# Two alternating buffer pairs for the split FFN hidden tile that feeds the down projection, and the handshake between the down matmuls and their adds

A Trainium2 kernel in raw Bass, reviewed for correctness before it was run.

## The reference

~~~python
import math
import jax, jax.numpy as jnp
from jax import lax
import numpy as np
D_MODEL = 1024
BATCH = 1
SEQ = 1024
DEPTH = 2
HEAD_DIM = 64
A_HEADS = D_MODEL // 4 // HEAD_DIM
A_WIDTH = A_HEADS * HEAD_DIM
B_HEADS = D_MODEL // 2 // (2 * HEAD_DIM)
B_QK = B_HEADS * 2 * HEAD_DIM
B_V = B_HEADS * 2 * HEAD_DIM
C_WIDTH = D_MODEL // 4
MIX_WIDTH = A_WIDTH + B_V + C_WIDTH
IN_COLS = 3 * A_WIDTH + 2 * B_QK + B_V + 3 * C_WIDTH
SPLITS = (A_WIDTH, 2 * A_WIDTH, 3 * A_WIDTH,
          3 * A_WIDTH + B_QK, 3 * A_WIDTH + 2 * B_QK, 3 * A_WIDTH + 2 * B_QK + B_V,
          3 * A_WIDTH + 2 * B_QK + B_V + C_WIDTH, 3 * A_WIDTH + 2 * B_QK + B_V + 2 * C_WIDTH)
DILATED_PATTERNS = ((128, 1), (512, 4), (2048, 16))
Q_BLOCK = 128
CONV_WIDTH = 3
D_FF = ((8 * D_MODEL // 3 + 127) // 128) * 128
ROPE_THETA = 500000.0
ROPE_FRACTION = 4
NORM_EPS = 1e-6
SUBLN_EPS = 1e-5
kernel_name = "hybrid_dilated_diffattn_shortconv_block"
def rms_norm(x, g, eps=NORM_EPS):
    xf = x.astype(jnp.float32)
    y = xf * lax.rsqrt(jnp.mean(xf * xf, axis=-1, keepdims=True) + eps)
    return (y * g.astype(jnp.float32)).astype(x.dtype)
def partial_rope(x, pos):
    e = x.shape[-1]
    r = e // ROPE_FRACTION
    half = r // 2
    inv = ROPE_THETA ** (-(jnp.arange(half, dtype=jnp.float32) * 2.0 / r))
    ang = pos.astype(jnp.float32)[..., None] * inv
    cos = jnp.cos(ang)[:, :, None, :]
    sin = jnp.sin(ang)[:, :, None, :]
    xr = x[..., :r].astype(jnp.float32)
    x1, x2 = xr[..., :half], xr[..., half:]
    rot = jnp.concatenate([x1 * cos - x2 * sin, x1 * sin + x2 * cos], axis=-1).astype(x.dtype)
    return jnp.concatenate([rot, x[..., r:]], axis=-1)
def causal_dwconv(x, w):
    c = x.shape[-1]
    return lax.conv_general_dilated(
        x, w.astype(x.dtype)[:, None, :], window_strides=(1,),
        padding=[(CONV_WIDTH - 1, 0)], dimension_numbers=('NWC', 'WIO', 'NWC'),
        feature_group_count=c)
def dilated_window_branch(q, k, v, window, dilation):
    b, s, h, e = q.shape
    steps = window // dilation
    L = s // dilation
    nblk = -(-L // steps)
    Lp = nblk * steps
    def to_blocks(t):
        t = t.reshape(b, L, dilation, h, t.shape[-1]).transpose(0, 2, 3, 1, 4)
        t = jnp.pad(t, ((0, 0), (0, 0), (0, 0), (0, Lp - L), (0, 0)))
        return t.reshape(b, dilation, h, nblk, steps, t.shape[-1])
    def with_prev(t):
        prev = jnp.pad(t, ((0, 0), (0, 0), (0, 0), (1, 0), (0, 0), (0, 0)))[:, :, :, :-1]
        return jnp.concatenate([prev, t], axis=4)
    qb = to_blocks(q)
    kc = with_prev(to_blocks(k))
    vc = with_prev(to_blocks(v))
    sc = jnp.einsum('brhnqe,brhnke->brhnqk', qb, kc, preferred_element_type=jnp.float32)
    qi = jnp.arange(steps)[:, None]
    kj = jnp.arange(2 * steps)[None, :]
    dist = qi + steps - kj
    key_idx = jnp.arange(nblk)[:, None, None] * steps + kj - steps
    valid = (dist >= 0) & (dist <= steps) & (key_idx >= 0)
    sc = jnp.where(valid, sc, -jnp.inf)
    m = jnp.max(sc, axis=-1, keepdims=True)
    p = jnp.exp(sc - m)
    l = jnp.sum(p, axis=-1, keepdims=True)
    o = jnp.einsum('brhnqk,brhnke->brhnqe', p, vc) / l
    def from_blocks(t):
        f = t.shape[-1]
        t = t.reshape(b, dilation, h, Lp, f)[:, :, :, :L]
        return t.transpose(0, 3, 1, 2, 4).reshape(b, s, h, f)
    return from_blocks(o), from_blocks(m), from_blocks(l)
def dilated_mixture_attention(q, k, v):
    outs = [dilated_window_branch(q, k, v, w, d) for (w, d) in DILATED_PATTERNS]
    m_all = outs[0][1]
    for _, m_i, _ in outs[1:]:
        m_all = jnp.maximum(m_all, m_i)
    num = 0.0
    den = 0.0
    for o_i, m_i, l_i in outs:
        w_i = l_i * jnp.exp(m_i - m_all)
        num = num + w_i * o_i
        den = den + w_i
    return num / den
def differential_attention(q1, q2, k1, k2, v, lam):
    b, s, h, e = q1.shape
    nqb = s // Q_BLOCK
    kpos = jnp.arange(s)
    def blocks(t):
        return t.reshape(b, nqb, Q_BLOCK, h, t.shape[-1]).transpose(1, 0, 2, 3, 4)
    def one_block(args):
        q1b, q2b, i = args
        qpos = i * Q_BLOCK + jnp.arange(Q_BLOCK)
        causal = kpos[None, :] <= qpos[:, None]
        def attn(qb, kk):
            sc = jnp.einsum('bqhe,bkhe->bhqk', qb, kk, preferred_element_type=jnp.float32)
            return jax.nn.softmax(jnp.where(causal, sc, -jnp.inf), axis=-1)
        a = attn(q1b, k1) - lam * attn(q2b, k2)
        return jnp.einsum('bhqk,bkhe->bqhe', a, v)
    o = lax.map(one_block, (blocks(q1), blocks(q2), jnp.arange(nqb)))
    return o.transpose(1, 0, 2, 3, 4).reshape(b, s, h, v.shape[-1])
def hybrid_mixer(h, pos, w_in, lq1, lk1, lq2, lk2, subln_g, conv_w, w_out, layer_idx):
    b, s, _ = h.shape
    proj = h @ w_in
    aq, ak, av, bq, bk, bv, cb, cc, ch = jnp.split(proj, SPLITS, axis=-1)
    scale = HEAD_DIM ** -0.5
    aq = partial_rope(aq.reshape(b, s, A_HEADS, HEAD_DIM), pos) * scale
    ak = partial_rope(ak.reshape(b, s, A_HEADS, HEAD_DIM), pos)
    av = av.reshape(b, s, A_HEADS, HEAD_DIM)
    o_a = dilated_mixture_attention(aq, ak, av).astype(h.dtype).reshape(b, s, A_WIDTH)
    bq = bq.reshape(b, s, B_HEADS, 2, HEAD_DIM)
    bk = bk.reshape(b, s, B_HEADS, 2, HEAD_DIM)
    q1 = partial_rope(bq[:, :, :, 0], pos) * scale
    q2 = partial_rope(bq[:, :, :, 1], pos) * scale
    k1 = partial_rope(bk[:, :, :, 0], pos)
    k2 = partial_rope(bk[:, :, :, 1], pos)
    bv = bv.reshape(b, s, B_HEADS, 2 * HEAD_DIM)
    lam_init = 0.8 - 0.6 * math.exp(-0.3 * layer_idx)
    lam = (jnp.exp(jnp.sum(lq1.astype(jnp.float32) * lk1.astype(jnp.float32)))
           - jnp.exp(jnp.sum(lq2.astype(jnp.float32) * lk2.astype(jnp.float32))) + lam_init)
    o_b = differential_attention(q1, q2, k1, k2, bv, lam)
    o_b = rms_norm(o_b, subln_g, SUBLN_EPS) * (1.0 - lam_init)
    o_b = o_b.astype(h.dtype).reshape(b, s, B_V)
    o_c = cb * causal_dwconv(cc * ch, conv_w)
    return jnp.concatenate([o_a, o_b, o_c], axis=-1) @ w_out
def conv_glu_ffn(h, w_up, conv_w, w_down):
    gu = h @ w_up
    g, u = jnp.split(gu, 2, axis=-1)
    g = causal_dwconv(g, conv_w)
    return (jax.nn.silu(g) * u) @ w_down
def setup_inputs(seed: int = 0) -> dict:
    key = jax.random.key(seed)
    ks = jax.random.split(key, 16)
    def nrm(k, shape, scale):
        return jax.random.normal(k, shape, jnp.float32) * scale
    return {
        "x": nrm(ks[0], (BATCH, SEQ, D_MODEL), 1.0),
        "positions": jnp.tile(jnp.arange(SEQ, dtype=jnp.int32)[None, :], (BATCH, 1)),
        "norm_mix_g": 1.0 + nrm(ks[1], (DEPTH, D_MODEL), 0.05),
        "w_in": nrm(ks[2], (DEPTH, D_MODEL, IN_COLS), D_MODEL ** -0.5),
        "lambda_q1": nrm(ks[3], (DEPTH, HEAD_DIM), 0.1),
        "lambda_k1": nrm(ks[4], (DEPTH, HEAD_DIM), 0.1),
        "lambda_q2": nrm(ks[5], (DEPTH, HEAD_DIM), 0.1),
        "lambda_k2": nrm(ks[6], (DEPTH, HEAD_DIM), 0.1),
        "subln_g": 1.0 + nrm(ks[7], (DEPTH, 2 * HEAD_DIM), 0.05),
        "conv_mix_w": nrm(ks[8], (DEPTH, CONV_WIDTH, C_WIDTH), CONV_WIDTH ** -0.5),
        "w_out": nrm(ks[9], (DEPTH, MIX_WIDTH, D_MODEL), MIX_WIDTH ** -0.5),
        "norm_ffn_g": 1.0 + nrm(ks[10], (DEPTH, D_MODEL), 0.05),
        "w_up": nrm(ks[11], (DEPTH, D_MODEL, 2 * D_FF), D_MODEL ** -0.5),
        "conv_ffn_w": nrm(ks[12], (DEPTH, CONV_WIDTH, D_FF), CONV_WIDTH ** -0.5),
        "w_down": nrm(ks[13], (DEPTH, D_FF, D_MODEL), D_FF ** -0.5),
        "final_g": 1.0 + nrm(ks[14], (D_MODEL,), 0.05),
    }
def reference(x, positions, norm_mix_g, w_in, lambda_q1, lambda_k1, lambda_q2, lambda_k2,
              subln_g, conv_mix_w, w_out, norm_ffn_g, w_up, conv_ffn_w, w_down, final_g):
    h = x
    for layer in range(DEPTH):
        hn = rms_norm(h, norm_mix_g[layer])
        h = h + hybrid_mixer(hn, positions, w_in[layer], lambda_q1[layer], lambda_k1[layer],
                             lambda_q2[layer], lambda_k2[layer], subln_g[layer],
                             conv_mix_w[layer], w_out[layer], layer)
        hn = rms_norm(h, norm_ffn_g[layer])
        h = h + conv_glu_ffn(hn, w_up[layer], conv_ffn_w[layer], w_down[layer])
    return rms_norm(h, final_g)
_drawn_inputs = setup_inputs
def setup_inputs(seed=0):
    import zlib
    import numpy as np
    out = dict(_drawn_inputs(seed))
    spreads = {}
    factors = {}
    for name, (base, spread) in spreads.items():
        noise = np.random.default_rng([zlib.crc32(name.encode()), seed]).standard_normal(out[name].shape)
        drawn = base * np.exp(spread * noise) if base else spread * noise
        out[name] = __import__('jax').numpy.asarray(drawn.astype(out[name].dtype))
    for name, factor in factors.items():
        out[name] = (out[name] * factor).astype(out[name].dtype)
    return out
~~~

## The kernel before

This version failed with a data race:

~~~text
RaceCondition: Single-core race (core 0)
WRITE(q_split) without proper synchronization with prior op READ(q_split) which is PE instruction #5604, but this WRITE is only synchronized with PE instructions through #5589.
Prior Instruction I-8958 :  PE Matmult out=[dt.float32@ps_set+3072:[[4096, 128], [1, 512]]] in=[dt.float32r@q_split_set:[[2048, 128], [1, 512]], dt.float32r@w_lo_set+1280:[[2048, 128], [1, 128]]] start_tensor_calc=False stop_tensor_calc=True tile_size=(128, 128) tile_position=(0, 0) 
Current Instruction I-16766 : ACT Activation wait:S[value_ready]>=22 out=[dt.float32r@q_split_set:[[2048, 128], [1, 1024]]] in=[dt.float32@k_next_set:[[1024, 128], [1, 1024]], 0, 1, 0] func=ActivationFunctionType.Copy  update:S[hi_ready]++1
~~~

Parts that the change does not touch are left out, as marked.

~~~python
import math
from contextlib import ExitStack
import numpy as np
import concourse.bass as bass
import concourse.mybir as mybir
P = 128
D_MODEL = 1024
SEQ = 1024
DEPTH = 2
HEAD_DIM = 64
A_UNITS = D_MODEL // 4 // P
B_UNITS = D_MODEL // 2 // P
C_UNITS = D_MODEL // 4 // P
D_FF = ((8 * D_MODEL // 3 + 127) // 128) * 128
F_TILES = D_FF // P
KT = D_MODEL // P
QB = SEQ // P
HALF = 512
TAPS = 3
DILATED = ((128, 1), (512, 4), (2048, 16))
ROPE_DIMS = HEAD_DIM // 4
ROPE_THETA = 500000.0
CHUNKS = P // ROPE_DIMS
CHUNK = SEQ // CHUNKS
NORM_EPS, SUBLN_EPS = 1e-6, 1e-5
SCALE = HEAD_DIM ** -0.5
NEG = -1e30
MIX_UNITS = A_UNITS + B_UNITS + C_UNITS
ATTENDING = A_UNITS + B_UNITS
LAYER_TILES = 4 * MIX_UNITS + 3 * F_TILES
TILES = DEPTH * LAYER_TILES
W_SLOTS = 2
DOWN_PAIRS = 3
ADDS = (F_TILES + 1) * KT
OUT_BY_DVE, OUT_BY_POOL = (0, 1, 2, 3, 4), (5, 6, 7)
V_CONV_MIX = 0
V_CONV_FFN = V_CONV_MIX + TAPS * C_UNITS
V_NEG_LAM = V_CONV_FFN + TAPS * F_TILES
V_SUBLN_SCALED = V_NEG_LAM + 1
LAY = V_SUBLN_SCALED + 1
V_FFN_G, V_NEXT_G = LAY, LAY + KT
V_SUBLN = V_NEXT_G + KT
V_LAMBDA = V_SUBLN + 1
V_LAM_INIT = V_LAMBDA + 4
V_ONE_LESS = V_LAM_INIT + 1
NV = V_ONE_LESS + 1
TWO_PI = 2 * math.pi
TURN_A = 6.28125
TURN_B = float(np.float32(int((TWO_PI - TURN_A) * 2 ** 20) / 2 ** 20))
TURN_C = TWO_PI - TURN_A - TURN_B
ROUNDER = 1.5 * 2 ** 23
SIN_END = 3.1415925
C0, C1 = ATTENDING, ATTENDING + 1
Q, K, V = 0, 1, 2
GATED_B, GATED_C, GATED_H = 0, 1, 2
BEFORE = ((0, Q), (0, K), (0, V), (1, Q))
DURING = (((1, K), (1, V), (C0, GATED_C), (C0, GATED_H)),
# ... lines 58 to 61 left out
PROJECTIONS = BEFORE + tuple(t for unit in DURING for t in unit)
PROJECTED = 2 * len(PROJECTIONS)
PROJECTED_V = tuple(2 * (PROJECTIONS.index((u, V)) + 1) for u in range(ATTENDING))
FINAL = ATTENDING - 1
EARLY, OPENED = (0, 1, 2), (3, 4)
LATE = (5, 6, 7)
NARROW = "narrow"
OUT_TILES = EARLY + OPENED + (NARROW,) + LATE
OUT_ORDER = OPENED + EARLY + LATE
OUT_EARLY = 2 * len(EARLY)
OUT_HALVES = OUT_EARLY + 2 * KT
LAYER_HALVES = PROJECTED + OUT_HALVES + 4 * F_TILES
MIX_ORDER = (0, 1, 2, 3, 6, 4, 7)
SPLIT_BY_POOL, SPLIT_BY_ACT = (0, 1, 2), ((3, 6), (4, 7))
# ... lines 76 to 81 left out
def down_tile(f):
    return 4 * MIX_UNITS + 2 + 3 * f + (2 if f < F_TILES - 1 else 0)
def weight_plan():
    plan, halves, downs = [], 0, 0
    for layer in range(DEPTH):
# ... lines 87 to 89 left out
        for m in OUT_TILES:
            halves += OUT_EARLY if m == NARROW else 2
            plan.append((layer, NARROW if m == NARROW else "out", m, "halves", halves))
        for f in range(F_TILES):
            for up in range(2):
                halves += 2
# ... lines 96 to 99 left out
        downs += 2 * KT
        plan.append((layer, "tile", down_tile(F_TILES - 1), "downs", downs))
    return plan
class Seen:
# ... lines 104 to 108 left out
def build(nc, x_t, positions, stream, vectors, first_g, rope, identity, causal, dilation, out_t):
    f32, f32r, bf16, i32 = (mybir.dt.float32, mybir.dt.float32r, mybir.dt.bfloat16, mybir.dt.int32)
    ALU, ACT = mybir.AluOpType, mybir.ActivationFunctionType
    saved_h = nc.dram_tensor("saved_h", (D_MODEL, SEQ), f32, kind="Internal").ap()
    plan = weight_plan()
    ctx = ExitStack()
    with ctx:
        def sbuf(name, shape, dtype=f32):
            return ctx.enter_context(nc.sbuf_tensor(name, shape, dtype))
        def sem(name):
            return ctx.enter_context(nc.semaphore(name))
# ... lines 120 to 124 left out
        w_lo = sbuf("w_lo", [P, W_SLOTS, D_MODEL], f32r)
        q_split = sbuf("q_split", [P, 2, SEQ], f32r)
        k_twice = sbuf("k_twice", [P, 2, SEQ], f32r)
        k_lo = sbuf("k_lo", [P, 2, SEQ], f32r)
        v_cur = sbuf("v_cur", [P, QB, P])
        q_next, k_next = sbuf("q_next", [P, SEQ]), sbuf("k_next", [P, SEQ])
        v_next = sbuf("v_next", [P, SEQ])
        prob = sbuf("prob", [P, 2, 2, SEQ])
        heads = sbuf("heads", [P, QB, P])
        rstd_all = sbuf("rstd_all", [P, SEQ])
        padded = sbuf("padded", [P, TAPS - 1 + SEQ])
        cos_t, sin_t = sbuf("cos_t", [P, SEQ]), sbuf("sin_t", [P, SEQ])
        eye, ones = sbuf("eye", [P, P]), sbuf("ones", [P, P])
        causal_mask = sbuf("causal_mask", [P, SEQ], bf16)
        dilated_mask = sbuf("dilated_mask", [P, SEQ])
        vec = sbuf("vec", [P, DEPTH, NV])
        gain = sbuf("gain", [P, KT])
        neg_top = sbuf("neg_top", [P, 2, 2])
        total_share = sbuf("total_share", [P, 2, 2, 2])
        total, share = total_share[:, 0, :, :], total_share[:, 1, :, :]
        head_sums = sbuf("head_sums", [P, QB])
        factor = sbuf("factor", [P, 2])
        rs = sbuf("rs", [P, 3, QB])
        ps = ctx.enter_context(nc.psum_tensor("ps", [P, 8, HALF], f32))
        mix_hi, mix_lo = q_split[:, 0, :], q_split[:, 1, :]
        shuffled, gated_x, gated_b = h[:, 5, :], h[:, 4, :], h[:, 5, :]
        turn_by = heads[:, 5, 0:2]
        lam, lam_exp = heads[:, 6, 0:2 * DEPTH], heads[:, 7, 0:2 * DEPTH]
        place, angle, turns = (v_cur[:, n, :] for n in range(3))
        sine, cosine = heads[:, 0, :], heads[:, 1, :]
        squares = (q_next[:, :], k_next[:, :], v_next[:, :], v_cur[:, :, :].rearrange("p b d -> p (b d)"),
                   padded[:, TAPS - 1:], prob[:, 0, 1, :], prob[:, 1, 0, :], prob[:, 1, 1, :])
        diagonal = prob[:, 0, 0, :]
        turned_groups = (padded[:, TAPS - 1:TAPS - 1 + HALF], padded[:, TAPS - 1 + HALF:])
        low, high = slice(0, HEAD_DIM), slice(HEAD_DIM, P)
        halves_of_t = (slice(0, HALF), slice(HALF, SEQ))
        def bank(b, n=1):
            return ps[:, b:b + n, :].rearrange("p b t -> p (b t)")
        PROJ, SCORE, TURNED, HEAD = 0, 2, 6, 7
        DOWN = SCORE
        SPARE = SCORE + 2
        IDLE = (SCORE + 1, SCORE + 3)
        LAST_DOWN = (SCORE, SCORE + 1, TURNED, HEAD)
        SUMS = (HEAD, TURNED)
        OPEN_BANKS = {OPENED[0]: (PROJ, PROJ + 1), OPENED[1]: (SCORE, SCORE + 2)}
        def groups(i, dilated):
            return [(j, b, min(4, i + 1 - b)) for j in ((1, 0) if dilated else (0,)) for b in range(0, i + 1, 4)]
        def half_added(layer, m, t):
            return (layer + 1) * ADDS - (2 - t) * KT + m + 1
        def gain_of(layer, column, m):
            return vec[:, layer, column + m:column + m + 1]
        stage_full = [sem(f"stage_full{s}") for s in range(W_SLOTS)]
        stage_free = sem("stage_free")
        w_ready = sem("w_ready")
        pool_seq = sem("pool_seq")
        vectors_in, gain_in = sem("vectors_in"), sem("gain_in")
        eye_in, masks_in = sem("eye_in"), sem("masks_in")
        pos_in, tables_in = sem("pos_in"), sem("tables_in")
        x_in = [[sem(f"x_in{t}_{m}") for m in range(KT)] for t in range(2)]
        h_saved = [sem(f"h_saved{m}") for m in range(KT)]
        h_back = [sem(f"h_back{m}") for m in range(KT)]
# ... lines 186 to 189 left out
        half_done, evac_done = sem("half_done"), sem("evac_done")
        down_done, add_done = sem("down_done"), sem("add_done")
        squares_ready, pairs_ready = [sem(f"squares_ready{t}") for t in range(2)], sem("pairs_ready")
        partial_ready, sum_done = sem("partial_ready"), sem("sum_done")
# ... lines 194 to 203 left out
        final_hi, final_lo = sem("final_hi"), sem("final_lo")
        value_ready, hi_ready, mix_ready = sem("value_ready"), sem("hi_ready"), sem("mix_ready")
        gate_ready, gate_used = sem("gate_ready"), sem("gate_used")
        conv_ready, silu_done = sem("conv_ready"), sem("silu_done")
# ... lines 208 to 218 left out
        def _(sp):
# ... lines 220 to 255 left out
            for layer in range(DEPTH):
# ... lines 257 to 264 left out
                load_h(layer)
                for _ in range(len(OUT_TILES) - 2 + 3 * F_TILES):
                    load(n)
                    n += 1
# ... lines 269 to 278 left out
        def _(pool):
            seen = Seen()
            used = {"halves": half_done, "downs": down_done}
            tile = [0]
            def split():
# ... lines 284 to 292 left out
                pool.wait_ge(pool_seq, seen(pool_seq))
                pool.tensor_tensor(w_lo[:, s, wide], stage[:, s, wide], w_hi[:, s, wide].bitcast(f32), ALU.subtract)\
                    .then_inc(pool_seq, 1)
                pool.wait_ge(pool_seq, seen(pool_seq))
# ... lines 297 to 319 left out
            def split_mix(layer, m):
                pool.wait_ge(mix_kept, 2 * (layer * FINAL + m + 1))
                pool.tensor_copy(x_hi[:, m, :], h[:, m, :]).then_inc(pool_seq, 1)
                pool.wait_ge(pool_seq, seen(pool_seq))
                pool.tensor_tensor(x_lo[:, m, :], h[:, m, :], x_hi[:, m, :].bitcast(f32), ALU.subtract)\
                    .then_inc(mix_by_pool, 1)
            for layer in range(DEPTH):
# ... lines 327 to 341 left out
                sums_and_splits()
                for _ in range(3 * F_TILES - 2):
                    split()
            for t in range(2):
# ... lines 346 to 354 left out
        def _(pe):
# ... lines 356 to 377 left out
                s = ready(n)
                take_bank(b)
                for k in range(KT):
                    if spreading and k == KT // 2:
                        spread(1)
                    ended = three_pass(bank(b), s, slice(k * P, (k + 1) * P), x_hi[:, k, halves_of_t[t]],
                                       x_lo[:, k, halves_of_t[t]], k == 0, k == KT - 1)
                half_ends(b, ended)
            def project(spreading=False):
                n = next_tile()
                project_half(n, 0, PROJ, spreading)
                project_half(n, 1, PROJ + 1)
            def out_rows(n, t, b, units, start, stop):
                s = n % W_SLOTS
                for u in units:
                    ended = three_pass(bank(b), s, slice(u * P, (u + 1) * P), x_hi[:, u, halves_of_t[t]],
                                       x_lo[:, u, halves_of_t[t]], start and u == units[0], stop and u == units[-1])
                return ended
            def down():
                s = ready(next_tile())
                pe.wait_ge(mix_ready, seen(mix_ready))
                for m in range(KT):
                    pair = m % DOWN_PAIRS
                    if pair in pair_held:
                        pe.wait_ge(add_done, pair_held[pair] + 1)
                    for t in range(2):
                        ended = three_pass(bank(DOWN + 2 * pair + t), s, slice(m * P, (m + 1) * P),
                                           mix_hi[:, halves_of_t[t]], mix_lo[:, halves_of_t[t]], True, True)
                    ended.then_inc(down_done, 1)
                    pair_held[pair] = down_tiles[0]
                    down_tiles[0] += 1
            def last_down(layer):
                s = ready(next_tile())
                pe.wait_ge(mix_ready, seen(mix_ready))
                for n in range(2 * KT):
                    t, m = n // KT, n % KT
                    pe.wait_ge(add_done, half_added(layer, 0, 0) - 1 + max(0, n - len(LAST_DOWN) + 1))
                    three_pass(bank(LAST_DOWN[n % len(LAST_DOWN)]), s, slice(m * P, (m + 1) * P),
                               mix_hi[:, halves_of_t[t]], mix_lo[:, halves_of_t[t]], True, True).then_inc(down_done, 1)
            def sum_squares(t):
                pe.wait_ge(partial_ready, seen(partial_ready))
                for b in range(QB // 2):
                    block_of_t = slice(t * HALF + b * P, t * HALF + (b + 1) * P)
                    ended = pe.matmul(ps[:, SUMS[t], b:b + 1], squares[0][:, block_of_t], ones[:, 0:1],
                                      start=True, stop=True)
                ended.then_inc(sum_done, 1)
            def spread(t):
                pe.wait_ge(diag_ready, seen(diag_ready))
                pe.matmul(bank(SCORE + t), ones[:, :], diagonal[:, halves_of_t[t]], start=True, stop=True)\
                  .then_inc(spread_done, 1)
            def start_normed(order):
                tiles = (next_tile(), next_tile())
                for t in range(2):
                    take_bank(PROJ + t)
                    for n, first_bank in zip(tiles, (PROJ, SPARE)):
                        s = ready(n)
                        for k in order:
# ... lines 435 to 453 left out
            def scores(g, i):
                keys, queries = (i + 1) * P, slice(i * P, (i + 1) * P)
                for j in (1, 0):
                    if g:
                        pe.wait_ge(top_done, 2 * (g - 1) + 2 - j)
                    for n in range(0, keys, HALF):
                        wide = min(HALF, keys - n)
                        out = ps[:, SCORE + 2 * j + n // HALF, 0:wide]
                        pe.matmul(out, q_split[:, j, queries], k_twice[:, j, n:n + wide], start=True, stop=False)
                        ended = pe.matmul(out, q_split[:, j, queries], k_lo[:, j, n:n + wide], start=False, stop=True)
                    ended.then_inc(score_done, 1)
            def turn_group(g, i, dilated, layer, u, n):
# ... lines 466 to 501 left out
            def attention(layer):
                first_half = layer * LAYER_HALVES
                project(spreading=True)
                project()
                for u in range(ATTENDING):
# ... lines 507 to 512 left out
                    for i in range(QB):
# ... lines 514 to 526 left out
                        elif i >= 2:
# ... lines 528 to 533 left out
                            take_bank(PROJ + i % 2)
                            half_ends(PROJ + i % 2, out_rows(n, i % 2, PROJ + i % 2, MIX_ORDER, True, True))
                        if i == 0:
                            pe.wait_ge(v_kept, 2 * (layer * ATTENDING + u + 1))
# ... lines 538 to 550 left out
            def out_projection(layer):
                opened = [next_tile() for _ in OPENED]
                for n, m in zip(opened, OPENED):
                    ready(n)
                    for t, b in enumerate(OPEN_BANKS[m]):
                        if m == OPENED[0]:
                            take_bank(b)
                        else:
                            pe.wait_ge(top_done, 2 * (step_of(layer, FINAL, QB - 1) + 1))
                        out_rows(n, t, b, MIX_ORDER, True, False)
                    if m == OPENED[0]:
                        turn_heads(layer, FINAL)
                pe.wait_ge(final_lo, 2 * (layer + 1))
                for n, m in zip(opened, OPENED):
                    for t, b in enumerate(OPEN_BANKS[m]):
                        half_ends(b, out_rows(n, t, b, (FINAL,), False, True))
                banks = [b for m in OPENED for b in OPEN_BANKS[m]]
                s = ready(next_tile())
                for n, m in enumerate(EARLY):
                    for t in range(2):
                        b = banks[(2 * n + t) % 4]
                        take_bank(b)
                        half_ends(b, three_pass(bank(b), s, slice(m * P, (m + 1) * P), x_hi[:, FINAL, halves_of_t[t]],
                                                x_lo[:, FINAL, halves_of_t[t]], True, True))
                for m in LATE:
                    n = next_tile()
                    ready(n)
                    for t in range(2):
                        take_bank(PROJ + t)
                        half_ends(PROJ + t, out_rows(n, t, PROJ + t, tuple(range(MIX_UNITS)), True, True))
            pe.wait_ge(lam_ready, seen(lam_ready))
            pe.matmul(ps[:, TURNED, 0:2 * DEPTH], ones[:, :], lam[:, :], start=True, stop=True).then_inc(lam_summed, 1)
            for layer in range(DEPTH):
                start_normed(tuple(range(KT)))
                attention(layer)
                out_projection(layer)
                start_normed(OUT_ORDER)
                project(spreading=True)
                project()
                down()
                for _ in range(F_TILES - 2):
                    project()
                    project()
                    down()
                last_down(layer)
            for t in range(2):
                sum_squares(t)
                spread(t)
        @block.scalar
        def _(act):
            seen = Seen()
            turned = [0]
            def head_tile(m, t, by):
                act.activation(x_hi[:, m, halves_of_t[t]], h[:, m, halves_of_t[t]], ACT.Copy, scale=by)\
                   .then_inc(x_hi_ready, 1)
            def square_tile(p, m, t):
                act.activation(squares[p][:, halves_of_t[t]], h[:, m, halves_of_t[t]], ACT.Square)\
                   .then_inc(squares_ready[t], 1)
            def keep_rstd(t):
                act.wait_ge(spread_done, seen(spread_done))
                act.activation(rstd_all[:, halves_of_t[t]], bank(SCORE + t), ACT.Copy).then_inc(rstd_ready, 1)
            def prepare_loaded():
                for t in range(2):
# ... lines 614 to 638 left out
            def keep_turned(g, i, dilated, n):
                size = groups(i, dilated)[n][2] * P
                act.wait_ge(turned_done, turned[0] + 1)
                act.activation(turned_groups[turned[0] % 2][:, 0:size], ps[:, TURNED, 0:size], ACT.Copy)\
                   .then_inc(turned_out, 1)
                turned[0] += 1
            def keep_v():
                act.wait_ge(v_turned, seen(v_turned))
                flat = v_cur[:, :, :].rearrange("p b d -> p (b d)")
                for t in range(2):
                    act.activation(flat[:, halves_of_t[t]], bank(IDLE[t]), ACT.Copy).then_inc(v_kept, 1)
            def keep_mix(layer, u):
                act.wait_ge(heads_turned, seen(heads_turned))
                by = 1.0 if u < A_UNITS else gain_of(layer, V_SUBLN_SCALED, 0)
                if u == FINAL:
                    for t in range(2):
                        act.activation(x_hi[:, u, halves_of_t[t]], bank(IDLE[t]), ACT.Copy, scale=by)\
                           .then_inc(final_hi, 1)
                else:
                    if layer:
                        act.wait_ge(h_saved[u], 16 * layer)
                    for t in range(2):
                        act.activation(h[:, u, halves_of_t[t]], bank(IDLE[t]), ACT.Copy, scale=by)\
                           .then_inc(mix_kept, 1)
            def keep_q(attended):
                act.wait_ge(next_ready, 2 * attended + 1)
                if attended % ATTENDING:
                    act.wait_ge(score_done, 2 * attended * QB)
                act.activation(q_split[low, 0, :], q_next[low, :], ACT.Copy).then_inc(hi_kept, 1)
                act.activation(q_split[high, 1, :], q_next[high, :], ACT.Copy).then_inc(hi_kept, 1)
            def cross_k(attended):
                act.wait_ge(next_ready, 2 * attended + 2)
                act.activation(k_twice[high, 0, :], k_next[low, :], ACT.Copy).then_inc(hi_kept, 1)
                act.activation(k_twice[low, 1, :], k_next[high, :], ACT.Copy).then_inc(hi_kept, 1)
            def exps(g, i):
                for j in (1, 0):
# ... lines 675 to 678 left out
            def keep_head(g, i, dilated):
                act.wait_ge(head_done, g + 1)
                act.wait_ge(share_ready, g + 1)
                if dilated:
                    for j in range(2):
                        act.activation(heads[:, i, HEAD_DIM * j:HEAD_DIM * (j + 1)],
                                       ps[:, HEAD, HEAD_DIM * j:HEAD_DIM * (j + 1)], ACT.Copy,
                                       scale=share[:, g % 2, j:j + 1]).then_inc(head_out, 1)
                else:
                    act.activation(heads[:, i, :], ps[:, HEAD, 0:P], ACT.Copy, scale=share[:, g % 2, 0:1])\
                       .then_inc(head_out, 1)
                    act.activation(ps[:, HEAD, P:2 * P], ps[:, HEAD, 0:P], ACT.Square,
                                   scale=share[:, g % 2, 0:1], accum_out=head_sums[:, i:i + 1]).then_inc(head_out, 1)
            def split_mix(layer, m):
                if m >= C0:
                    act.wait_ge(conv_done, layer * C_UNITS + m - C0 + 1)
                act.activation(x_hi[:, m, :], h[:, m, :], ACT.Copy).then_inc(mix_hi_done, 1)
            def attention(layer):
                attended = layer * ATTENDING
# ... lines 698 to 716 left out
                            if i == 0:
                                act.wait_ge(half_done, layer * LAYER_HALVES + PROJECTED)
                            for m in SPLIT_BY_ACT[i]:
                                split_mix(layer, m)
                        for n in range(1, many):
                            keep_turned(g, i, dilated, n)
                            if u < FINAL and i == QB - 1 and n == max(1, many - 2):
                                exps(g + 1, 0)
                        keep_head(g, i, dilated)
                keep_mix(layer, FINAL)
            def conv_center(out, tap):
                act.wait_ge(gate_ready, seen(gate_ready))
                act.activation(out, padded[:, TAPS - 1:], ACT.Copy, scale=tap).then_inc(gate_used, 1)
            def hidden(layer, f):
                conv_center(k_next[:, :], gain_of(layer, V_CONV_FFN + TAPS * f, 2))
                act.wait_ge(conv_ready, seen(conv_ready))
                act.activation(k_next[:, :], k_next[:, :], ACT.Silu).then_inc(silu_done, 1)
                act.wait_ge(value_ready, seen(value_ready))
                act.activation(mix_hi, k_next[:, :], ACT.Copy).then_inc(hi_ready, 1)
            act.dma_start(place.bitcast(i32), positions).then_inc(pos_in, 16)
            act.dma_start(turn_by[:, :], rope).then_inc(pos_in, 16)
            act.dma_start(gain[:, :], first_g).then_inc(gain_in, 16)
            for t in range(2):
                for m in range(KT):
                    act.dma_start(h[:, m, halves_of_t[t]], x_t[m * P:(m + 1) * P, halves_of_t[t]])\
                       .then_inc(x_in[t][m], 16)
            act.dma_start(eye[:, :], identity).then_inc(eye_in, 16)
            act.dma_start(causal_mask[:, :], causal).then_inc(masks_in, 16)
            act.dma_start(dilated_mask[:, :], dilation).then_inc(masks_in, 16)
            act.wait_ge(angle_ready, seen(angle_ready))
            for wave, out in ((turns, sine), (place, cosine)):
                act.activation(out, wave, ACT.Sin).then_inc(act_seq, 1)
                act.wait_ge(act_seq, seen(act_seq))
            act.wait_ge(lam_summed, seen(lam_summed))
            act.activation(lam_exp[:, :], ps[:, TURNED, 0:2 * DEPTH], ACT.Exp).then_inc(lam_exped, 1)
            act.wait_ge(gain_in, 16)
            prepare_loaded()
# ... lines 754 to 757 left out
            for layer in range(DEPTH):
# ... lines 759 to 763 left out
                keep_rstd(1)
                for f in range(F_TILES):
                    hidden(layer, f)
                prepare_next(layer)
            for m in OUT_BY_POOL:
                act.activation(h[:, m, :], h[:, m, :], ACT.Copy, scale=gain_of(DEPTH - 1, V_NEXT_G, m))\
                   .then_inc(out_scaled, 1)
            keep_rstd(0)
            keep_rstd(1)
        @block.vector
        def _(dve):
# ... lines 775 to 787 left out
            def absorb(t, order, g_of):
                for m in order:
                    dve.wait_ge(x_hi_ready, seen(x_hi_ready))
                    dve.scalar_tensor_tensor(x_lo[:, m, halves_of_t[t]], h[:, m, halves_of_t[t]], g_of(m),
                                             x_hi[:, m, halves_of_t[t]].bitcast(f32),
                                             ALU.mult, ALU.subtract).then_inc(x_lo_ready, 1)
            def add_down(m):
                dve.wait_ge(down_done, adds[0] + 1)
                dve.tensor_tensor(h[:, m, :], bank(DOWN + 2 * (m % DOWN_PAIRS), 2), h[:, m, :], ALU.add)\
                   .then_inc(add_done, 1)
                adds[0] += 1
            def add_last_down():
                dve.wait_ge(add_done, adds[0])
                for n in range(2 * KT):
                    t, m = n // KT, n % KT
                    dve.wait_ge(down_done, adds[0] + 1)
                    dve.tensor_tensor(h[:, m, halves_of_t[t]], bank(LAST_DOWN[n % len(LAST_DOWN)]),
                                      h[:, m, halves_of_t[t]], ALU.add).then_inc(add_done, 1)
# ... lines 806 to 859 left out
            def keep_k(attended):
                dve.wait_ge(next_ready, 2 * attended + 2)
                if attended % ATTENDING:
                    dve.wait_ge(score_done, 2 * attended * QB)
                dve.tensor_copy(k_twice[low, 0, :], k_next[low, :]).then_inc(dve_seq, 1)
                dve.tensor_copy(k_twice[high, 1, :], k_next[high, :]).then_inc(dve_seq, 1)
            def keep_rests(attended):
                dve.wait_ge(hi_kept, 4 * attended + 2)
                dve.tensor_tensor(q_split[high, 0, :], q_next[low, :], q_split[low, 0, :].bitcast(f32), ALU.subtract)\
                   .then_inc(dve_seq, 1)
                dve.tensor_tensor(q_split[low, 1, :], q_next[high, :], q_split[high, 1, :].bitcast(f32), ALU.subtract)\
                   .then_inc(dve_seq, 1)
                dve.wait_ge(dve_seq, seen(dve_seq, 4))
                dve.tensor_tensor(k_lo[low, 0, :], k_next[low, :], k_twice[low, 0, :].bitcast(f32), ALU.subtract)\
                   .then_inc(dve_seq, 1)
                dve.tensor_tensor(k_lo[high, 1, :], k_next[high, :], k_twice[high, 1, :].bitcast(f32), ALU.subtract)\
# ... lines 876 to 926 left out
            def split_mix(m):
                dve.wait_ge(mix_hi_done, seen(mix_hi_done))
                dve.tensor_tensor(x_lo[:, m, :], h[:, m, :], x_hi[:, m, :].bitcast(f32), ALU.subtract)\
                   .then_inc(mix_lo_done, 1)
            def evacuate_projection(layer, u, i):
                unit, group = DURING[u][i // 2]
                if unit < ATTENDING:
                    out = (q_next[:, :], k_next[:, :], v_next[:, :])[group]
                    if group == K and i % 2 == 0:
                        dve.wait_ge(hi_kept, 4 * (layer * ATTENDING + u + 1))
# ... lines 937 to 945 left out
            def attention(layer):
                attended = layer * ATTENDING
                for t in range(2):
                    if t:
                        end_norm()
                    for out, first_bank in ((q_next[:, :], PROJ), (k_next[:, :], SPARE)):
                        evacuate(t, out, first_bank + t)
                if layer:
# ... lines 954 to 957 left out
                evacuate(0, v_next[:, :], PROJ)
                rotate(k_next)
                evacuate(1, v_next[:, :], PROJ + 1)
                keep_k(attended)
# ... lines 962 to 967 left out
                for u in range(ATTENDING):
                    for i in range(QB):
# ... lines 970 to 983 left out
                        if u == 0 and i == 1 or 0 < u < FINAL and i == 3:
                            rotate(k_next)
                        if 0 < u < FINAL and i == 1:
                            rotate(q_next)
# ... lines 988 to 1006 left out
            def out_projection(layer):
                dve.wait_ge(final_hi, 2 * (layer + 1))
                for t in range(2):
                    dve.scalar_tensor_tensor(x_lo[:, FINAL, halves_of_t[t]], bank(IDLE[t]),
                                             gain_of(layer, V_SUBLN_SCALED, 0),
                                             x_hi[:, FINAL, halves_of_t[t]].bitcast(f32), ALU.mult, ALU.subtract)\
                       .then_inc(final_lo, 1)
                banks = [b for m in OPENED for b in OPEN_BANKS[m]]
# ... lines 1015 to 1021 left out
                    for t in range(2):
                        add_out(layer, m, t, PROJ + t)
            def convolve_gates(layer, f):
                dve.wait_ge(evac_done, half[0])
                dve.sem_inc(gate_ready, 1)
                dve.wait_ge(gate_used, seen(gate_used))
                for back in (1, 2):
                    tap = gain_of(layer, V_CONV_FFN + TAPS * f, TAPS - 1 - back)
                    dve.scalar_tensor_tensor(k_next[:, :], padded[:, TAPS - 1 - back:TAPS - 1 - back + SEQ], tap,
                                             k_next[:, :], ALU.mult, ALU.add).then_inc(dve_seq, 1)
                    dve.wait_ge(dve_seq, seen(dve_seq))
                dve.sem_inc(conv_ready, 1)
            def value():
                dve.wait_ge(silu_done, seen(silu_done))
                dve.wait_ge(evac_done, half[0])
                dve.tensor_tensor(k_next[:, :], k_next[:, :], q_next[:, :], ALU.mult).then_inc(dve_seq, 1)
                dve.wait_ge(dve_seq, seen(dve_seq))
                dve.sem_inc(value_ready, 1)
            def value_rest():
                dve.wait_ge(hi_ready, seen(hi_ready))
                dve.tensor_tensor(mix_lo, k_next[:, :], mix_hi.bitcast(f32), ALU.subtract).then_inc(mix_ready, 1)
            def hidden(layer, f):
                gate, up = padded[:, TAPS - 1:], q_next[:, :]
                if f:
                    for t in range(2):
                        evacuate(t, gate, PROJ + t)
                    convolve_gates(layer, f)
                    for t in range(2):
                        evacuate(t, up, PROJ + t)
                else:
                    for t in range(2):
                        if t:
                            end_norm()
                        evacuate(t, gate, PROJ + t)
                        evacuate(t, up, SPARE + t)
                    convolve_gates(layer, f)
                if f < F_TILES - 1:
                    if f:
                        for m in range(KT):
                            add_down(m)
                    value()
                    value_rest()
                else:
                    value()
                    for m in range(KT):
                        if m == 2:
                            value_rest()
                        add_down(m)
            dve.memset(ones[:, :], 1.0).then_inc(dve_seq, 1)
            dve.wait_ge(dve_seq, seen(dve_seq))
            dve.memset(padded[:, 0:TAPS - 1], 0.0).then_inc(dve_seq, 1)
            dve.wait_ge(dve_seq, seen(dve_seq))
            dve.memset(sin_t[:, :], 0.0).then_inc(dve_seq, 1)
            dve.wait_ge(dve_seq, seen(dve_seq))
            dve.memset(cos_t[:, :], 1.0).then_inc(dve_seq, 1)
            dve.wait_ge(dve_seq, seen(dve_seq))
            dve.sem_inc(tables_free, 1)
            dve.wait_ge(vectors_in, 16)
            for layer in range(DEPTH):
                for n in range(2):
                    c = V_LAMBDA + 2 * n
                    dve.tensor_tensor(lam[:, 2 * layer + n:2 * layer + n + 1], vec[:, layer, c:c + 1],
                                      vec[:, layer, c + 1:c + 2], ALU.mult).then_inc(dve_seq, 1)
                    dve.wait_ge(dve_seq, seen(dve_seq))
            dve.sem_inc(lam_ready, 1)
# ... lines 1087 to 1112 left out
            for layer in range(DEPTH):
                c = slice(V_NEG_LAM, V_NEG_LAM + 1)
                dve.tensor_tensor(vec[:, layer, c], lam_exp[:, 2 * layer + 1:2 * layer + 2],
                                  lam_exp[:, 2 * layer:2 * layer + 1], ALU.subtract).then_inc(dve_seq, 1)
                dve.wait_ge(dve_seq, seen(dve_seq))
                dve.tensor_tensor(vec[:, layer, c], vec[:, layer, c],
                                  vec[:, layer, V_LAM_INIT:V_LAM_INIT + 1], ALU.subtract).then_inc(dve_seq, 1)
                dve.wait_ge(dve_seq, seen(dve_seq))
                dve.tensor_tensor(vec[:, layer, V_SUBLN_SCALED:V_SUBLN_SCALED + 1],
# ... lines 1122 to 1126 left out
            for layer in range(DEPTH):
# ... lines 1128 to 1133 left out
                start_norm(OUT_ORDER, lambda m: gain_of(layer, V_FFN_G, m))
                for f in range(F_TILES):
                    hidden(layer, f)
                add_last_down()
# ... lines 1138 to 1148 left out
def weight_stream(w_in, w_out, w_up, w_down):
# ... lines 1150 to 1158 left out
    for layer in range(DEPTH):
        tiles += [projection(w_in[layer], c) for c in units[0]]
        for u in range(MIX_UNITS):
            if u + 1 < MIX_UNITS:
                tiles += [projection(w_in[layer], c) for c in units[u + 1]]
            tiles.append(w_out[layer, u * P:(u + 1) * P])
        for f in range(F_TILES):
            tiles += [projection(w_up[layer], f * P), projection(w_up[layer], D_FF + f * P)]
            if f:
                tiles.append(w_down[layer, (f - 1) * P:f * P])
        tiles.append(w_down[layer, (F_TILES - 1) * P:])
    return np.stack(tiles)
def masks_by_distance():
# ... lines 1172 to 1176 left out
def kernel(x, positions, norm_mix_g, w_in, lambda_q1, lambda_k1, lambda_q2, lambda_k2, subln_g, conv_mix_w,
# ... lines 1178 to 1200 left out
    rope = np.stack([np.tile(freq, 2), np.repeat([-1.0, 1.0], half)], axis=1).astype(np.float32)
# ... lines 1202 to 1215 left out
    ins = [nc.dram_tensor(n, a.shape, mybir.dt.from_np(a.dtype), kind="ExternalInput").ap() for n, a in arrays.items()]
    out = nc.dram_tensor("out_t", (D_MODEL, SEQ), mybir.dt.float32, kind="ExternalOutput").ap()
# ... lines 1218 to 1221 left out
~~~

## The change

The hi and lo parts of each gated FFN tile now alternate by the parity of `f` between the two planes of `q_split` and the two planes of `k_twice`, both idle once attention is over. ScalarE and VectorE can then write tile `f` while TensorE still multiplies tile `f - 1`. For the last tile this lets `value()` run before the previous tile's down results are added, so that `last_down` starts sooner. No SBUF is added, and the semaphores stay as they were.

~~~diff
--- before.py
+++ after.py
@@ -145,9 +145,9 @@
         head_sums = sbuf("head_sums", [P, QB])
         factor = sbuf("factor", [P, 2])
         rs = sbuf("rs", [P, 3, QB])
         ps = ctx.enter_context(nc.psum_tensor("ps", [P, 8, HALF], f32))
-        mix_hi, mix_lo = q_split[:, 0, :], q_split[:, 1, :]
+        mix_hi, mix_lo = ([m[:, n, :] for m in (q_split, k_twice)] for n in range(2))
         shuffled, gated_x, gated_b = h[:, 5, :], h[:, 4, :], h[:, 5, :]
         turn_by = heads[:, 5, 0:2]
         lam, lam_exp = heads[:, 6, 0:2 * DEPTH], heads[:, 7, 0:2 * DEPTH]
         place, angle, turns = (v_cur[:, n, :] for n in range(3))
@@ -163,8 +163,9 @@
         PROJ, SCORE, TURNED, HEAD = 0, 2, 6, 7
         DOWN = SCORE
         SPARE = SCORE + 2
         IDLE = (SCORE + 1, SCORE + 3)
+        LAST = (F_TILES - 1) % 2
         LAST_DOWN = (SCORE, SCORE + 1, TURNED, HEAD)
         SUMS = (HEAD, TURNED)
         OPEN_BANKS = {OPENED[0]: (PROJ, PROJ + 1), OPENED[1]: (SCORE, SCORE + 2)}
         def groups(i, dilated):
@@ -392,18 +393,18 @@
                 for u in units:
                     ended = three_pass(bank(b), s, slice(u * P, (u + 1) * P), x_hi[:, u, halves_of_t[t]],
                                        x_lo[:, u, halves_of_t[t]], start and u == units[0], stop and u == units[-1])
                 return ended
-            def down():
+            def down(f):
                 s = ready(next_tile())
                 pe.wait_ge(mix_ready, seen(mix_ready))
                 for m in range(KT):
                     pair = m % DOWN_PAIRS
                     if pair in pair_held:
                         pe.wait_ge(add_done, pair_held[pair] + 1)
                     for t in range(2):
                         ended = three_pass(bank(DOWN + 2 * pair + t), s, slice(m * P, (m + 1) * P),
-                                           mix_hi[:, halves_of_t[t]], mix_lo[:, halves_of_t[t]], True, True)
+                                           mix_hi[f % 2][:, halves_of_t[t]], mix_lo[f % 2][:, halves_of_t[t]], True, True)
                     ended.then_inc(down_done, 1)
                     pair_held[pair] = down_tiles[0]
                     down_tiles[0] += 1
             def last_down(layer):
@@ -412,9 +413,10 @@
                 for n in range(2 * KT):
                     t, m = n // KT, n % KT
                     pe.wait_ge(add_done, half_added(layer, 0, 0) - 1 + max(0, n - len(LAST_DOWN) + 1))
                     three_pass(bank(LAST_DOWN[n % len(LAST_DOWN)]), s, slice(m * P, (m + 1) * P),
-                               mix_hi[:, halves_of_t[t]], mix_lo[:, halves_of_t[t]], True, True).then_inc(down_done, 1)
+                               mix_hi[LAST][:, halves_of_t[t]], mix_lo[LAST][:, halves_of_t[t]], True, True)\
+                        .then_inc(down_done, 1)
             def sum_squares(t):
                 pe.wait_ge(partial_ready, seen(partial_ready))
                 for b in range(QB // 2):
                     block_of_t = slice(t * HALF + b * P, t * HALF + (b + 1) * P)
@@ -586,13 +588,13 @@
                 out_projection(layer)
                 start_normed(OUT_ORDER)
                 project(spreading=True)
                 project()
-                down()
-                for _ in range(F_TILES - 2):
+                down(0)
+                for f in range(1, F_TILES - 1):
                     project()
                     project()
-                    down()
+                    down(f)
                 last_down(layer)
             for t in range(2):
                 sum_squares(t)
                 spread(t)
@@ -731,9 +733,9 @@
                 conv_center(k_next[:, :], gain_of(layer, V_CONV_FFN + TAPS * f, 2))
                 act.wait_ge(conv_ready, seen(conv_ready))
                 act.activation(k_next[:, :], k_next[:, :], ACT.Silu).then_inc(silu_done, 1)
                 act.wait_ge(value_ready, seen(value_ready))
-                act.activation(mix_hi, k_next[:, :], ACT.Copy).then_inc(hi_ready, 1)
+                act.activation(mix_hi[f % 2], k_next[:, :], ACT.Copy).then_inc(hi_ready, 1)
             act.dma_start(place.bitcast(i32), positions).then_inc(pos_in, 16)
             act.dma_start(turn_by[:, :], rope).then_inc(pos_in, 16)
             act.dma_start(gain[:, :], first_g).then_inc(gain_in, 16)
             for t in range(2):
@@ -1036,11 +1038,11 @@
                 dve.wait_ge(evac_done, half[0])
                 dve.tensor_tensor(k_next[:, :], k_next[:, :], q_next[:, :], ALU.mult).then_inc(dve_seq, 1)
                 dve.wait_ge(dve_seq, seen(dve_seq))
                 dve.sem_inc(value_ready, 1)
-            def value_rest():
+            def value_rest(f):
                 dve.wait_ge(hi_ready, seen(hi_ready))
-                dve.tensor_tensor(mix_lo, k_next[:, :], mix_hi.bitcast(f32), ALU.subtract).then_inc(mix_ready, 1)
+                dve.tensor_tensor(mix_lo[f % 2], k_next[:, :], mix_hi[f % 2].bitcast(f32), ALU.subtract).then_inc(mix_ready, 1)
             def hidden(layer, f):
                 gate, up = padded[:, TAPS - 1:], q_next[:, :]
                 if f:
                     for t in range(2):
@@ -1059,14 +1061,14 @@
                     if f:
                         for m in range(KT):
                             add_down(m)
                     value()
-                    value_rest()
+                    value_rest(f)
                 else:
                     value()
                     for m in range(KT):
                         if m == 2:
-                            value_rest()
+                            value_rest(f)
                         add_down(m)
             dve.memset(ones[:, :], 1.0).then_inc(dve_seq, 1)
             dve.wait_ge(dve_seq, seen(dve_seq))
             dve.memset(padded[:, 0:TAPS - 1], 0.0).then_inc(dve_seq, 1)
~~~

## The check

The check is the build for the chip, then a run in the instruction-level simulator with its race detector on. The run must end, and the outputs must be finite and agree with the reference within bounds. The ways it can end:

A. it passes
B. a data race: two accesses to the same memory (SBUF, PSUM or DRAM) that nothing orders, a PSUM bank conflict among them
C. a semaphore race: a wait that different increments can meet, or an increment or clear that is not ordered with a wait and can change what the wait sees
D. deadlock or hang: instructions wait on each other for ever, whether the build finds the cycle, the simulator stops, or the run times out
E. NaN or inf turns up in an output or on the way
F. wrong values: finite, but they differ from the reference by more than the check allows
G. a read of memory that was never written or still holds another tile's data, or an access out of bounds
H. the build refuses the kernel: no space, an operand or instruction that the hardware rules do not allow, or a check of the builder such as low-precision accumulation
I. the chip stops the program with an error

## The review, before the run

**The reported race.** `F_TILES` is 22, so `value_ready >= 22` is `f = 21` of layer 0. There `value()` runs before the `add_down` calls, so `down(20)` could still be reading `q_split`. Now `f = 21` writes `k_twice` (`LAST = 21 % 2 = 1`) and `down(20)` reads `q_split`. The previous reader of `k_twice` in this phase is `down(19)`. All eight of its adds precede `value()` in `hidden(20)`, so this hazard is closed. `value_rest(21)` at `m == 2` is safe for the same reason.

**Unpacking and dtypes.** The generator gives `mix_hi = [q_split[:,0], k_twice[:,0]]` and `mix_lo = [q_split[:,1], k_twice[:,1]]`. Both tensors are f32r `[P, 2, SEQ]`. PE calls `down(0)`, then `down(1)` to `down(20)`, then `last_down`; the parities match the writers. Safe.

**`k_twice` against attention.**
- Entering the FFN, the last `scores` reads precede the FFN projections in PE order, and DVE waits for those projections before `value_ready`. Safe.
- Entering layer 1, `keep_k` runs on DVE after `add_last_down`, which waits for all 16 `down_done` increments of `last_down`.
- `cross_k` waits on `next_ready`, which should follow evacuation of projections issued after `last_down`.
- Both planes are rewritten in full before layer 1's scores. `k_lo` is untouched.

**mix_ready, hi_ready, value_ready.** Each is raised once per `f` and awaited once per `f`. No count changes.

**`last_down` in layer 0.** `half_added(0,0,0) - 1` is 184 - 16 = 168, which is 21 tiles times 8 adds. From `n = 4` on, each bank waits for the add four places earlier. Banks 2, 3, 6 and 7 are safe.

**PSUM pairs in layer 1: the least trusted place.** `down` guards reuse of a bank pair with `pe.wait_ge(add_done, pair_held[pair] + 1)`, where `pair_held[pair] = down_tiles[0]`. `down_tiles[0]` grows only in `down`: 21 × 8 = 168 per layer. `last_down` raises `down_done` 16 times and DVE answers with 16 `add_done` increments, but `last_down` never advances `down_tiles[0]`. No visible line in the main loop or `out_projection` does so either.

Layer 1 therefore starts with `add_done = 184` and `down_tiles[0] = 168`:
- `down(0)`, `m = 0` fills banks 2 and 3 and records 168.
- `m = 3` uses the same pair and waits for `add_done >= 169`, already true at 184. The add that frees the banks is number 185.
- Every later `f` has the same deficit of 16, more than the 8 adds of one tile. The `mix_ready` wait protects only the start of each `down`; the waits from `m = 3` on hold nothing.

DVE's `add_down(0)` for this tile comes in `hidden(1)`, after two evacuations and a convolution. It waits for `down_done >= 185`, which covers only PE's `m = 0`. PE's `m = 3` overwrite (`start` True) of banks 2 and 3 is thus unordered with that DVE read. The Trainium skill's PSUM page says that a PE write and a VectorE access to the same bank and quadrant must be kept apart by semaphore. The sums would also be wrong, but the race detector should object first.

Layer 0 cannot show this, because both counts start at zero. The earlier run stopped at the end of layer 0, so it says nothing about layer 1. Only a hidden line that adjusts `down_tiles` would rescue it.

**Deadlock.** `down(20)` needs adds from `hidden(21)`. Those need the `f = 21` projections, which PE issues earlier, and ScalarE's Silu and its Copies for `f = 21`. `last_down` needs `value_rest(21)`, which needs adds 0 and 1 of `down(20)`. There is no cycle. The short waits release too early, never too late.

**Numerics and memory.** The three-pass product is unchanged. There is no new allocation and no unwritten read.

Chances: A 9%, B 82%, C 2%, D 2%, E 1%, F 2%, G 1%, H 1%, I 0%.

Forecast: B

## The result

The version failed with a data race.

~~~text
PsumBankConflict: PSUM bank conflict (core 0): DVE READ(ps) and the earlier PE WRITE(ps) both use PSUM bank 2, partitions 0-31, and nothing orders them: the earlier instruction is PE instruction #8414 and engine DVE is only synchronized with PE instructions through #8399. Two engines may not access one 2048-byte PSUM bank within the same 32-partition quadrant at the same time, reads included and whether or not their bytes overlap (here partitions 0-127 on PE and 0-127 on DVE): the bank is one single-ported RAM per partition and the hardware does not arbitrate. On trn2 the NEFF runs to completion and NRT reports TRAINIUM_NC_ERROR_TYPE_PSUM_COLLISION (NRT_EXEC_COMPLETED_WITH_ERR, code 1004), a colliding read can return corrupted data and a colliding Activation or DVE write is mostly dropped; measured for every pairing of a PE write, an Activation read or write and a DVE read or write in one block, clean across quadrants and across banks. Order the two with a semaphore wait, or put them on different banks. (neuron-cc's scheduler fences such pairs, in a pass concourse does not run; Tile serializes the accesses to each PSUM bank.)
Prior Instruction I-12480 :  PE Matmult out=[dt.float32@ps_set+1024:[[4096, 128], [1, 512]]] in=[dt.float32r@q_split_set:[[2048, 128], [1, 512]], dt.float32r@w_lo_set+384:[[2048, 128], [1, 128]]] start_tensor_calc=False stop_tensor_calc=True tile_size=(128, 128) tile_position=(0, 0) 
Current Instruction I-21006 : DVE TensorTensor wait:S[down_done]>=185 out=[dt.float32@h_set:[[8192, 128], [1, 1024]]] in=[dt.float32@ps_set+1024:[[4096, 128], [1, 1024]], dt.float32@h_set:[[8192, 128], [1, 1024]]] op=AluOpType.add  update:S[add_done]++1
~~~

## The repair

A later version passed the same check. Against the failing version:

~~~diff
--- before.py
+++ after.py
@@ -410,18 +410,19 @@
             def last_down(layer):
                 s = ready(next_tile())
                 pe.wait_ge(mix_ready, seen(mix_ready))
                 for n in range(2 * KT):
                     t, m = n // KT, n % KT
                     pe.wait_ge(add_done, half_added(layer, 0, 0) - 1 + max(0, n - len(LAST_DOWN) + 1))
                     three_pass(bank(LAST_DOWN[n % len(LAST_DOWN)]), s, slice(m * P, (m + 1) * P),
                                mix_hi[LAST][:, halves_of_t[t]], mix_lo[LAST][:, halves_of_t[t]], True, True)\
                         .then_inc(down_done, 1)
+                down_tiles[0] += 2 * KT
             def sum_squares(t):
                 pe.wait_ge(partial_ready, seen(partial_ready))
                 for b in range(QB // 2):
                     block_of_t = slice(t * HALF + b * P, t * HALF + (b + 1) * P)
                     ended = pe.matmul(ps[:, SUMS[t], b:b + 1], squares[0][:, block_of_t], ones[:, 0:1],
                                       start=True, stop=True)
                 ended.then_inc(sum_done, 1)
             def spread(t):
                 pe.wait_ge(diag_ready, seen(diag_ready))
@@ -761,18 +762,20 @@
                 keep_rstd(0)
                 keep_rstd(1)
                 attention(layer)
                 prepare_ffn(layer)
                 keep_rstd(0)
                 keep_rstd(1)
                 for f in range(F_TILES):
                     hidden(layer, f)
                 prepare_next(layer)
+            for t in range(2):
+                act.wait_ge(squares_ready[t], KT * (2 * DEPTH + 1))
             for m in OUT_BY_POOL:
                 act.activation(h[:, m, :], h[:, m, :], ACT.Copy, scale=gain_of(DEPTH - 1, V_NEXT_G, m))\
                    .then_inc(out_scaled, 1)
             keep_rstd(0)
             keep_rstd(1)
         @block.vector
         def _(dve):
             seen = Seen()
             half, adds = [0], [0]
~~~

## Which parts matter

Each of these was run through the same check:

- only the part of the repair at lines 419 to 419 (from `def sum_squares(t):`) of the failing version: failed with a data race ("RaceCondition: Single-core race (core 0) / WRITE(h) without proper synchronization with prior op READ(h) which is Activation instruction #983, but this WRITE is only synchronized with Activation instructions through #977. / Prior Instruction I-17681 : ACT Activation wait:S[add_done]>=358 out=[dt.float32@prob_set+1024:[[4096, 128], [1, 512]]] in=[dt.float32@h_set+5120:[[8192, 128], [1, 512]], 0, 1, 0] func=ActivationFunctionType.Square  update:S[squares_ready0]++1")
- only the part of the repair at lines 770 to 770 (from `for m in OUT_BY_POOL:`) of the failing version: failed with a data race, as before

## Why

The fault is not in the changed lines. `down` protects each PSUM bank pair with `pe.wait_ge(add_done, pair_held[pair] + 1)`, where `pair_held[pair]` is a copy of `down_tiles[0]`. That Python counter must equal the number of down results issued before this one, because VectorE raises `add_done` once per result. `down` advances it with `down_tiles[0] += 1`, but `last_down` issues 16 results and never advances it.

Layer 0 ends with 21 × 8 + 16 = 184 adds, while `down_tiles[0]` stands at 168. The first `down(0)` of layer 1 fills banks 2 and 3 for `m = 0` and records 168. At `m = 3` the same pair comes round and TensorE waits for `add_done >= 169`, which is already met. The add that frees the pair is number 185.

The message matches this count:
- The VectorE instruction waits for `down_done>=185`. It is the first add of layer 1 and reads 1024 columns from `ps_set+1024`, banks 2 and 3.
- The TensorE write goes to bank 2 with `w_lo_set+384`, which is the weight slice of `m = 3` (3 × 128), and reads `q_split`, the pair for even `f`.
- VectorE knows TensorE through #8399; the write is #8414. Taking three matmuls per `three_pass`, whose body is left out, `m = 1` and `m = 2` make 12 and the first half of `m = 3` makes 3. Together they are the 15 between the two numbers.

The add was therefore ordered only after `m = 0`, and nothing put the `m = 3` overwrite behind it.

The change under review did its own job. The earlier race at `value_ready` 22 is gone, and the run reached layer 1. It had stopped in layer 0 before, so the stale counter could not show.

`down_tiles[0] += 2 * KT` is the cure. Layer 1 then records 184 and waits for 185, so the order is real. Run alone, it removes the bank conflict, and the run fails later on a second fault.

That fault concerns `h`. The unprotected read is a `Square` waiting for `add_done>=358`. It reads `h_set+5120`, which is `m = 5`, and 358 is `half_added(1, 5, 0)`, so it belongs to the final norm. The printed text does not show the writing instruction. The likely one is ScalarE's in-place `act.activation(h[:, m, :], h[:, m, :], ACT.Copy, ...)` over `OUT_BY_POOL`, since the repair puts its wait on that engine just before that loop.

The wait asks for `KT * (2 * DEPTH + 1)`, that is 40 squares per half, or five norms of eight tiles. It has nothing to do with the bank conflict: run alone, the version fails as before. Both parts are needed to pass.

The body of `prepare_next` is left out, so the exact place of the `Square` in ScalarE's order is inferred.

## On a chip

The bank conflict can do harm: the page "PSUM — Partial Sum Buffer" of the Trainium skill says that a TensorE write meeting a VectorE access in one bank and quadrant raises an error and can return wrong data. Even without an overlap in time, the code lets `m = 3` overwrite the `m = 0` product before it is added to `h`. For the second race, a write after a read that both appear to be on ScalarE, nothing shown says whether a chip would go wrong.

## The review in hindsight

The review named the fault, the place and the letter. The step that decided it was to carry the counters into the second layer: "`last_down` never advances `down_tiles[0]`", giving 184 against 168 and a wait for 169 where 185 was needed. It also saw that the earlier run had stopped in layer 0 and so vouched for nothing in layer 1.

One detail is loose. It puts the first add "after two evacuations and a convolution", while `hidden` at `f = 1` evacuates two halves of the gate, convolves, then evacuates two halves of the up projection. The conclusion does not depend on it.

The second race, on `h`, is not mentioned. The loop over `OUT_BY_POOL` is printed, but `prepare_next`, which comes just before it, is left out, so the reads could not be placed from the text.

## What to carry to other kernels

When a wait value comes from a counter kept while the code is built, list every place that raises the semaphore and check that each one advances the counter. Work the numbers at the start of the second trip of the outer loop, since a step missed at the end of one trip first shows in the next. A wait value that is too low does not hang the kernel; it lets work through early. A run that stops at its first race says nothing about the code after it: here two more races stood behind the one that was fixed.
